# A change to a kernel

A Trainium2 kernel in raw Bass. Each change is traced through the code before it is run; then its result is given, and at the end why.

## The inputs

From the reference program:

~~~python
D_MODEL = 1024
BATCH = 1
SEQ = 512
DEPTH = 1
DEC_BATCH = 8
DEC_SEQ = 4
PAST_LEN = 512
PAGE_SIZE = 128
MIX_WIDTH = D_MODEL
HG_HEADS = 4
HG_DIM = (MIX_WIDTH // 2) // HG_HEADS
HG_WIDTH = HG_HEADS * HG_DIM
HG_CHUNK = 32
MB_HEADS = 8
MB_DIM = (MIX_WIDTH - HG_WIDTH) // MB_HEADS
MB_WIDTH = MB_HEADS * MB_DIM
MB_BLOCK = 256
MB_TOPK = 3
MB_QBLK = 64
IN_WIDTHS = (HG_WIDTH, HG_WIDTH, HG_WIDTH, HG_WIDTH, MB_WIDTH, MB_WIDTH, MB_WIDTH)
IN_PROJ = sum(IN_WIDTHS)
MEM_LEN = 256
XA_HEADS = 4
XA_DIM = D_MODEL // XA_HEADS
N_GROUPS = 4
EXP_PER_GROUP = 8
N_EXPERTS = N_GROUPS * EXP_PER_GROUP
EXP_TOPK = 2
D_EXPERT = D_MODEL
MOE_BLK = 128
RMS_EPS = 1e-6
kernel_name = 'hymba_hgrn2_moba_hmoe_step'
~~~

## The kernel

This version passes the check below. Parts that the changes do not touch are left out, as marked.

~~~python
from contextlib import ExitStack
import numpy as np
import concourse.bass as bass
from concourse import mybir
F32 = mybir.dt.float32
U32 = mybir.dt.uint32
I32 = mybir.dt.int32
ACT = mybir.ActivationFunctionType
ALU = mybir.AluOpType
AX = mybir.AxisListType.X
P = 128
D = 1024
KC = D // P
SEQ = 512
NT = SEQ // P
NB, NQ = 8, 4
NS = NB * NQ
TOK = SEQ + NS
TILES = [(i, P) for i in range(NT)] + [(NT, NS)]
# ... lines 20 to 24 left out
PAST = NPG * PAGE
# ... lines 26 to 28 left out
NE = NG * EPG
# ... lines 30 to 34 left out
NEG = -1e30
def constants():
# ... lines 37 to 60 left out
    sb = np.full((P, PAST + 2 * NS), NEG)
    sb[:, :PAST] = -slope[:, None] * (PAST + q[:, None] - np.arange(PAST)[None])
    for g in range(2):
        for k in range(NS):
            ok = (k // NQ == 4 * g + b) & (k % NQ <= q)
            sb[:, PAST + NS * g + k] = np.where(ok, -slope * (q - k % NQ), NEG)
    c["c_sbias"] = sb
# ... lines 68 to 73 left out
OUTS = [("y_prompt", (1, SEQ, D)), ("y_sample", (NB, NQ, D)), ("hg_prompt", (1, 1, HG, HD, HD)),
# ... lines 75 to 79 left out
WBLOCKS = [("w_in", IN[n], n) for n in ("mk", "hf", "hq", "mq", "mv", "hg", "hi")] + \
# ... lines 81 to 83 left out
WPOS = {n: i for i, (_, _, n) in enumerate(WBLOCKS)}
LAST_HALF = [NT] + list(range(NT))
X1_HALF = [0, 1, 2, 3, NT]
CROSS_ORDER = [("XS", 0), ("XS", 1), ("XPT", 0), ("XS", 2), ("XOT", 0), ("XPT", 1), ("XS", 3), ("XOT", 1),
# ... lines 88 to 94 stand in the diff
    jobs = []
    def add(eng, *name):
        jobs.append((name, eng))
    def turned(what, tiles):
        for i, _ in tiles:
            add("A", what, i, 0)
            add("V", what, i, 1)
    def all_of(eng, what, numbers=range(5)):
        for n in numbers:
# ... lines 104 to 107 left out
    for i, _ in TILES:
        turned("hT", TILES[i:i + 1])
# ... lines 110 to 112 left out
    add("A", "hf", "rows")
    all_of("A", "hf")
    add("A", "hq", "rows")
    all_of("V", "hq")
    add("A", "mq", "rows")
# ... lines 118 to 131 left out
    turned("memT", TILES[:MT])
# ... lines 133 to 149 left out
    def keys_turned(what, b, engines="AVAV"):
        for c in range(4):
            add(engines[c], what, b, c)
    keys_turned("KT", 0, "AAAA")
    keys_turned("KT", 1)
    add("A", "o", NT)
# ... lines 156 to 163 stand in the diff
    add("V", "x1", 0, 2)
    keys_turned("KT", 4)
    add("A", "Pt", 0)
    add("V", "Ptn", 0)
    keys_turned("KT", 5)
    add("A", "Os", 0)
    add("V", "x1", 0, 3)
    keys_turned("KT", 6)
    add("V", "OsT", 0)
    keys_turned("KT", 7)
# ... lines 174 to 188 left out
    def first_half(what, samples):
        for i, _ in TILES:
# ... lines 191 to 198 left out
    add("A", "xq", 0, "rows")
    add("V", "xq", 0, 3)
    add("A", "xq", 0, 4)
    add("A", "xq", 1, "rows")
# ... lines 203 to 233 left out
class Banks:
    def __init__(self, nc, psum, sem):
        self.psum = psum
# ... lines 237 to 263 left out
        self.sem, self.n = sem, 0
# ... lines 265 to 270 left out
def step_kernel(nc, a):
    with ExitStack() as ctx:
        def sb(name, shape, dt=F32):
            return ctx.enter_context(nc.sbuf_tensor(name, shape, dt))
        def sem(name):
            return ctx.enter_context(nc.semaphore(name))
        ring = sb("ring", [P, 12, 2, D])
        r_x = sb("r_x", [P, 5 * D])
        r_h = sb("r_h", [P, KC * TOK])
        r_mix = sb("r_mix", [P, KC * TOK])
        r_c = sb("r_c", [P, 16 * TOK])
        spare = sb("spare", [P, 2 * D])
        gain = spare[:, 0:D]
        ident = sb("ident", [P, P])
        maskd = spare[:, D:D + SEQ]
        early = sb("early", [P, 2400])
        masks = sb("masks", [P, NS])
        bsel = sb("bsel", [P, NB])
        gcol = sb("gcol", [P, 2, KC])
        mvs = spare[0:NS, D + SEQ:2 * D]
        srows = sb("srows", [P, P])
        before = sb("before", [P, P])
        ones = sb("ones", [P, P])
        iota = sb("iota", [P, P])
        tokid = sb("tokid", [P, 5])
        steps = sb("steps", [P, 8])
        lbl = sb("lbl", [P, 2, HG])
# ... lines 298 to 306 stand in the diff
        dl = sb("dl", [P, HG, NCH + NB])
        stat = sb("stat", [P, 4, 2 * NT])
        table = sb("table", [P, NBLK // 2], U32)
        atts = sb("atts", [P, HG * NS])
        slot_tok = sb("slot_tok", [P, NBLK])
        slot_gate = sb("slot_gate", [P, NBLK])
        ovi = sb("ovi", [1, 1 + XBLK], I32)
        gates = sb("gates", [P, 2, 5])
        psum_t = ctx.enter_context(nc.psum_tensor("psum", [P, 8, 512], F32))
        psum = [psum_t[:, n, :] for n in range(8)]
        tok_rows = nc.dram_tensor("tok_rows", [TOK, D], F32, kind="Internal").ap()
# ... lines 318 to 332 left out
        xr = part(r_x, 0, 5, D)
        hT = part(r_h, 0, KC, TOK)
        mixT = part(r_mix, 0, KC, TOK)
        hn = [part(r_c, D * n, D) for n in range(2)]
# ... lines 337 to 419 left out
        sel = [part(early, TOK * (1 + u), TOK) for u in range(2)]
# ... lines 421 to 429 left out
        ys = [part(r_c, 3072 + 512 * n, 512) for n in range(2)]
        he = [part(r_c, 8 * TOK + 512 * n, 512) for n in range(2)]
        h2 = [part(r_c, 8 * TOK + 1024 + 512 * n, 512) for n in range(2)]
        late_ys = [part(r_c, 6400 + 512 * u, 512) for u in range(2)]
        late_sel = [part(r_c, 6400 + 1024 + TOK * u, TOK) for u in range(2)]
        yout = [part(r_c, at, D) for at in (0, D, 2 * D, 8 * TOK, 8 * TOK + D)]
        J = Banks(nc, psum, sem)
        x_in = [sem(f"x{i}_in") for i in range(5)]
        gain0_in, gain_in = sem("gain0_in"), sem("gain_in")
        const_in = sem("const_in")
        ident_in = sem("ident_in")
        w_in = [sem(f"wslot{n}_in") for n in range(2)]
# ... lines 442 to 444 left out
        k_in = [sem(f"k{n}_in") for n in range(3)]
        v_in = sem("v_in")
        xk_in = [sem(f"xk{n}_in") for n in range(3)]
        xv_in = sem("xv_in")
        xr_in = [sem(f"xr{n}_in") for n in range(2)]
        rtw_in = sem("router_weights_in")
        rooted = sem("rooted")
        normed = sem("normed")
# ... lines 453 to 459 left out
        qx_done = sem("qx_done")
# ... lines 461 to 463 left out
        xr_new = sem("xr_new")
        first_in = {n: sem(f"moe_first_w{n}_in") for n in (2, 3)}
# ... lines 466 to 470 left out
        sel_made, sum_full, sum_free = sem("selections_made"), sem("sums_full"), sem("sums_free")
        late_sel_made, late_sum_full, late_sum_free = (sem(f"late_{n}") for n in ("selections_made", "sums_full", "sums_free"))
        out_mk, out_mv, out_s, out_memv = (sem(f"out_{n}") for n in ("mk", "mv", "s", "memv"))
        out_memk = [sem(f"out_memk{n}") for n in range(2)]
        out_s0 = [sem(f"out_s0_{n}") for n in range(2)]
        rows_out = [sem(f"rows{n}_out") for n in range(2)]
        a_step, v_step, p_step = sem("act_step"), sem("dve_step"), sem("pool_step")
        wm_in = [sem(f"moe_place{p}_in") for p in range(8)]
        up_used, down_used = sem("moe_up_weights_used"), sem("moe_down_weights_used")
        xg_in = sem("xg_in")
        xt_full, xt_free = sem("xt_full"), sem("xt_free")
        up_exp, up_free = sem("up_exp"), sem("up_free")
        ht_full, ht_free = sem("ht_full"), sem("ht_free")
        y_free = sem("y_free")
        dve_moe = sem("dve_moe_steps")
        fin_out = sem("fin_out")
# ... lines 487 to 494 left out
        y_rows = a["y_prompt"].rearrange("b (i p) d -> p (b i) d", p=P)
        y_samp = a["y_sample"].rearrange("b t d -> (b t) d")
        def rows(i):
            return P if i < NT else NS
        def tok(i):
            return slice(P * i, P * i + rows(i))
        last = {"hf": ("hf", 4), "hq": ("hq", 4), "mk": ("mk", 4), "mq": ("mq", 4), "mv": ("mv", 4),
                "hi": ("hi", 4), "hg": ("hg", 4)}
        for n in range(2):
            last[f"o{n}"] = ("x1", n, NT)
            last[f"xk{n}"] = ("mem", n, 1)
            last[f"xv{n}"] = ("mem", 2 + n, 1)
            last[f"xq{n}"] = ("xq", n, 4)
            last[f"xo{n}"] = ("x2", n, (NT, LAST_HALF[-1])[n])
        w_moe = [a["w1"][0], a["w3"][0], a["w2"][0]]
        def moe_place(p):
            if p in (2, 3):
                return part((r_h, r_mix)[p - 2], 0, 4, D)
            q = p if p < 2 else p - 2
            return ring[:, 2 * q:2 * q + 2, :, :].rearrange("p a b n -> p (a b) n")
# ... lines 515 to 521 left out
        pairs_of_rows = {2: (part(r_c, 2048, 2, D), part(spare, 0, 2, D)),
                         3: (part(r_c, 8 * TOK, 2, D), part(r_c, 8 * TOK + 2 * D, 2, D))}
# ... lines 524 to 527 left out
        def moe_chunk(r, e):
            m, q = (r % 2, r // 2) if r < 4 else (2, r - 4)
            return w_moe[m][e][512 * q:512 * (q + 1), :].rearrange("(p a) n -> p a n", a=4)
        def load_pages(eng, pages, dst, pool_name, b, s):
            for j in range(NPG):
                src = a[pool_name][0][bass.ds(pages[b][j], 1)].rearrange("a r h d -> (a r) (h d)")
                eng.dma_start(dst[:, j, :], src).then_inc(s, 16)
        @block.sync
        def _(sp):
            for i in range(NT):
                sp.dma_start(xr[:, i, :], x_rows[:, i, :]).then_inc(x_in[i], 16)
                if i == 0:
                    sp.dma_start(gain[:, :], a["g_mix"].to_broadcast([P, D])).then_inc(gain0_in, 16)
            sp.dma_start(xr[0:NS, NT, :], x_samp).then_inc(x_in[NT], 16)
            def weights(tag):
                n = WPOS[tag]
                name, col, _ = WBLOCKS[n]
                if n >= 2:
                    J.wait_filled(sp, *last[WBLOCKS[n - 2][2]])
                src = a[name][0].rearrange("(k p) n -> p k n", p=P)[:, :, 512 * col:512 * (col + 1)]
                if tag == "mk":
                    sp.dma_start(wslot[n % 2][:, 0:KC // 2, :], src[:, 0:KC // 2, :]).then_inc(w_first_in, 16)
                    sp.dma_start(wslot[n % 2][:, KC // 2:, :], src[:, KC // 2:, :]).then_inc(w_in[n % 2], 16)
                    return
                sp.dma_start(wslot[n % 2], src).then_inc(w_in[n % 2], 16)
# ... lines 553 to 569 left out
            sp.wait_ge(qx_done, 1)
# ... lines 571 to 579 left out
            J.wait_filled(sp, "KT", 0, 3)
            key_pages(3)
            J.wait_filled(sp, "KT", 1, 3)
# ... lines 583 to 585 left out
            for b in (5, 6, 7):
                J.wait_filled(sp, "KT", b - 3, 3)
# ... lines 588 to 602 left out
            for r in range(2, 6):
                sp.dma_start(moe_place(r + 2), moe_chunk(r, int(r < 4))).then_inc(wm_in[r + 2], 16)
            sp.wait_ge(out_mv, 32)
            sp.wait_ge(out_memv, 16)
            for n in range(2):
                sp.dma_start(pairs_of_rows[2][n], moe_chunk(2, 0)[:, 2 * n:2 * n + 2, :]).then_inc(first_in[2], 16)
            J.wait_filled(sp, "XOsT", 1, 1)
            sp.dma_start(moe_place(3), moe_chunk(1, 1)).then_inc(wm_in[3], 16)
            def slot_of(half):
                J.wait_filled(sp, *last[f"xo{half}"])
                r = WPOS[f"xo{half}"] % 2
                sp.dma_start(moe_place(r), moe_chunk(r, 0)).then_inc(wm_in[r], 16)
            def behind_output(i):
                J.wait_filled(sp, "x2", 1, i)
                sp.dma_start(first_row(3, i), moe_chunk(3, 0)[:, i, :]).then_inc(first_in[3], 16)
# ... lines 618 to 624 left out
            sp.dma_start(moe_place(2), moe_chunk(0, 1)).then_inc(wm_in[2], 16)
            def up_first(b, n):
                for r in range(2):
                    p = up_block(n, r) % 8
                    if n == 2 and isinstance(b, int):
# ... lines 630 to 632 left out
                    sp.dma_start(moe_place(p), moe_chunk(r, b + n)).then_inc(wm_in[p], 16)
            def up_second(b, n):
                for r in range(2, 4):
                    p = up_block(n, r) % 8
                    sp.wait_ge(up_used, 4 * b + (4 * n - 5 + r))
                    sp.dma_start(moe_place(p), moe_chunk(r, b + n)).then_inc(wm_in[p], 16)
            def down_weights(b, n):
                for q in range(2):
# ... lines 641 to 643 left out
                    sp.dma_start(moe_place(p), half).then_inc(wm_in[p], 16)
# ... lines 645 to 651 left out
            down_weights(NE - 4, 1)
            up_first(NE - 4, 3)
            up_second(NE - 4, 3)
            down_weights(NE - 4, 2)
# ... lines 656 to 666 stand in the diff
                            ex = sp.value_load(ovi[0:1, bass.ds(2 * j + (u + 1), 1)], min_val=0, max_val=NE - 1)
# ... lines 668 to 676 stand in the diff
            for n, (buf, name) in enumerate(CONSTS):
                if n == 1:
                    pool.wait_ge(x_in[NT], 16)
                full = buf[:, :] if len(buf.shape) == 2 else buf[:, :, :].rearrange("p a b -> p (a b)")
# ... lines 681 to 685 left out
            pool.wait_ge(normed, 5)
# ... lines 687 to 689 left out
            pool.dma_start(gain[:, :], a["g_mem"].to_broadcast([P, D])).then_inc(gain_in, 16)
# ... lines 691 to 694 left out
            pool.wait_ge(normed, 7)
            pool.dma_start(gain[:, :], a["g_cross"].to_broadcast([P, D])).then_inc(gain_in, 16)
# ... lines 697 to 700 left out
            for n in range(2):
                pool.wait_ge(out_s0[n], 16)
                pool.dma_start(xr[:, 2 * n:2 * n + 2, :], x_rows[:, 2 * n:2 * n + 2, :]).then_inc(xr_in[n], 16)
            pool.wait_ge(out_s, 16)
            pool.dma_start(xr[0:NS, NT, :], x_samp).then_inc(xr_in[1], 16)
# ... lines 706 to 733 left out
            pool.dma_start(gain[:, :], a["g_final"].to_broadcast([P, D])).then_inc(gain_in, 16)
            for c in range(2, NE // 2):
                gather(c)
            pool.wait_ge(ov_routed, 1)
# ... lines 738 to 743 stand in the diff
            st = Steps(a_step)
            def rstd_root(n, src, width, out_junk):
                r = src.shape[0]
                st.did(act.activation(out_junk, src, ACT.Square, accum_out=ss[0:r, n:n + 1]))
                st.settle(act)
                act.activation(y0[0:r, n:n + 1], ss[0:r, n:n + 1], ACT.Abs_reciprocal_sqrt, scale=1.0 / width, bias=EPS)\
                    .then_inc(rooted, 1)
            def norm_root(n, src, junk=None):
                r = src.shape[0]
                rstd_root(n, src, D, hn[n % 2][0:r, :] if junk is None else junk)
            def evac(out, *name, view=None):
                J.wait_filled(act, *name)
                src = J.bank(*name)
                J.empties(act.activation(out, view(src) if view else src, ACT.Copy), *name)
            def sample_rows(*what):
                evac(srows[:, :], *what, "rows", view=lambda s: s[:, 0:P])
            def turned(what, i):
                evac(hT[:, 0:4, tok(i)], what, i, 0,
                     view=lambda s: s.rearrange("p (k t) -> p k t", k=4)[:, :, 0:rows(i)])
            def rows_evac(dst, what, i):
# ... lines 764 to 767 left out
                for n in range(4):
                    ins = act.activation(dst[0:NS, P * n:P * (n + 1)], J.bank(what, i)[NS * n:NS * (n + 1), 0:P], ACT.Copy)
                J.empties(ins, what, i)
            for i, r in TILES:
# ... lines 772 to 774 left out
                norm_root(i, xr[0:r, i, :])
# ... lines 776 to 848 left out
            for i, r in TILES:
                J.wait_filled(act, "hg", i)
                out, src = (gh[:, i, :], J.bank("hg", i)) if i < NT else (ghs, J.bank("hg", i)[:, 0:P])
                act.activation(out, src, ACT.Exp, scale=-1.0).then_inc(exped, 1)
# ... lines 853 to 872 left out
            def head_squares(i):
                J.wait_filled(act, "o", i)
                act.wait_ge(o_gated, i + 1)
                src = J.bank("o", i)
# ... lines 877 to 886 left out
            def probs(p, n):
                act.wait_ge(s_share, 2 * NT * p + n + 1)
                x = pb[n % 2][n // 2]
                act.activation(x, x, ACT.Copy, scale=stat[:, 3, n:n + 1]).then_inc(s_prob, 1)
# ... lines 891 to 933 left out
            act.activation(hy0[:, 0:NT, :], hss[:, 0:NT, :], ACT.Abs_reciprocal_sqrt, scale=1.0 / HD, bias=EPS).then_inc(o_root, 1)
# ... lines 935 to 937 left out
            def keys_turned(b):
                if b >= 2:
                    act.wait_ge(sc_full, b // 2)
                for c in (range(4) if b == 0 else (0, 2)):
                    evac(kT[b % 2][:, c, :], "KT", b, c)
# ... lines 943 to 957 left out
            act.activation(hy0[:, NT, 0:1], hss[:, NT, 0:1], ACT.Abs_reciprocal_sqrt, scale=1.0 / HD, bias=EPS).then_inc(o_root, 1)
# ... lines 959 to 1052 left out
            for n, i in enumerate(LAST_HALF):
                x, y, row = xr[0:rows(i), i, :], slice(12 + n, 13 + n), hn[n % 2][0:rows(i), :]
# ... lines 1055 to 1057 left out
                st.did(act.activation(row, x, ACT.Square, accum_out=ss[0:rows(i), y]))
                turned("h3T", i)
                st.settle(act)
                act.activation(y0[0:rows(i), y], ss[0:rows(i), y], ACT.Abs_reciprocal_sqrt, scale=1.0 / D, bias=EPS)\
                    .then_inc(rooted, 1)
                act.wait_ge(scaled, n + 1)
                st.did(act.activation(row, x, ACT.Copy, scale=nt[0:rows(i), 2, y]))
                st.settle(act)
                act.dma_start(tok_rows[P * i:P * i + rows(i), :], row).then_inc(rows_out[n % 2], 16)
# ... lines 1067 to 1069 left out
            def rows_turned(j):
                act.wait_ge(xt_full, j + 1)
                for k in range(4):
                    ins = act.activation(xT[:, 4 + k, :], psum[1][:, P * k:P * (k + 1)], ACT.Copy, scale=gcol[:, 1, 4 + k:5 + k])
                ins.then_inc(xt_free, 1)
            def gate_exp(j, c):
# ... lines 1076 to 1078 left out
                    act.wait_ge(up_free, 2 * j + (c - 1))
                act.activation(he[u], psum[2 + 2 * u], ACT.Exp, scale=-1.0).then_inc(up_exp, 1)
            def down(j, c, late=False):
                u = c % 2
# ... lines 1083 to 1089 stand in the diff
                gate_exp(j, 1)
                rows_turned(j + 1)
                down(j, 0)
            rows_turned(0)
# ... lines 1094 to 1099 left out
            act.wait_ge(ov_routed, 1)
            n_ov = act.value_load(ovi[0:1, 0:1], min_val=0, max_val=XBLK)
            gate_exp(NE // 2 - 1, 0)
            down(NE // 2 - 1, -1)
# ... lines 1104 to 1109 stand in the diff
                        rows_turned(j)
# ... lines 1111 to 1120 stand in the diff
            act.wait_ge(out_memk[0], 16)
            act.wait_ge(out_memk[1], 16)
            act.wait_ge(out_memv, 16)
            act.wait_ge(out_s0[0], 16)
            act.wait_ge(out_s0[1], 16)
        @block.vector
        def _(dve):
# ... lines 1128 to 1131 left out
            def evac(out, *name, view=None):
                J.wait_filled(dve, *name)
                src = J.bank(*name)
                J.empties(dve.tensor_copy(out, view(src) if view else src), *name)
# ... lines 1136 to 1140 left out
            def norm_scale(n, src, out):
                r = src.shape[0]
                dve.wait_ge(rooted, n + 1)
                y = refined(y0[0:r, n:n + 1], ss[0:r, n:n + 1], D, [nt[0:r, k, n:n + 1] for k in range(3)], 1)
                dve.scalar_tensor_tensor(out=out, in0=src, scalar=y, in1=gain[0:r, :], op0=ALU.mult, op1=ALU.mult)\
                    .then_inc(normed, 1)
            def turned(what, i):
                evac(hT[:, 4:8, tok(i)], what, i, 1,
                     view=lambda s: s.rearrange("p (k t) -> p k t", k=4)[:, :, 0:rows(i)])
            dve.wait_ge(gain0_in, 16)
            for i, r in TILES:
                norm_scale(i, xr[0:r, i, :], hn[i % 2][0:r, :])
# ... lines 1153 to 1182 left out
            def decayed(h):
# ... lines 1184 to 1213 left out
                if h == 3:
                    dve.wait_ge(gain_in, 16)
# ... lines 1216 to 1255 left out
            def sample_queries_apart():
# ... lines 1257 to 1263 left out
                ins.then_inc(qx_done, 1)
# ... lines 1265 to 1313 left out
            def softmax_stats(src, col, sem_max, n=1):
                dve.tensor_reduce(stat[:, 1, col:col + n], src, AX, ALU.max, negate=True).then_inc(sem_max, 1)
            def probs(p, col, sem_exp, count, sem_prob):
                dve.wait_ge(sem_exp, count)
# ... lines 1318 to 1375 left out
            def keys_turned(b):
                if b >= 2:
                    dve.wait_ge(sc_full, b // 2)
                for c in (1, 3):
                    evac(kT[b % 2][:, c, :], "KT", b, c)
            def sample_probs(g):
# ... lines 1382 to 1384 left out
                dve.tensor_tensor(sx[:, 0:PAST], sbias[:, 0:PAST], psum[6], ALU.add).then_inc(sc_free, 1)
# ... lines 1386 to 1405 left out
            def add_rows(tag, half, i):
                J.wait_filled(dve, tag, half, i)
                x = xr[0:rows(i), i, 512 * half:512 * (half + 1)]
# ... lines 1409 to 1415 left out
            def first_half(what, meanwhile):
                for i, _ in TILES:
# ... lines 1418 to 1420 left out
            def cross_norm(n):
                i = X1_HALF[n]
                norm_scale(7 + n, xr[0:rows(i), i, :], hnx[n % 2][0:rows(i), :])
            keys_turned(1)
            gate_applied(NT)
            for n in range(8):
# ... lines 1427 to 1434 stand in the diff
            dve.wait_ge(xr_in[1], 32)
            add_rows("x1", 0, 2)
            keys_turned(4)
            new_probs_turned(0)
            keys_turned(5)
            add_rows("x1", 0, 3)
            keys_turned(6)
            out_turned(0)
            keys_turned(7)
# ... lines 1444 to 1447 left out
            dve.wait_ge(gain_in, 32)
# ... lines 1449 to 1505 left out
            ins.then_inc(qx_done, 1)
# ... lines 1507 to 1625 left out
            dve.tensor_scalar(table[:, 0:NE // 2], psum[6][:, 0:NE // 2], float(NONE), None, ALU.add).then_inc(routed, 1)
# ... lines 1627 to 1695 left out
            def selections(j, out, made):
                for u in range(2):
                    slot = bass.ds(2 * j + u, 1)
                    dve.tensor_scalar(out[u], toks, slot_tok[:, slot], slot_gate[:, slot], ALU.is_equal, ALU.mult).then_inc(made, 1)
            def sample_rows_added(bank):
                for c in range(4):
                    x = xr[0:NS, NT, :].rearrange("p (h c n) -> p h c n", h=2, c=4)[:, :, c, :]
                    ins = dve.tensor_tensor(x, x, psum_t[NS * c:NS * (c + 1), bank:bank + 2, 0:P], ALU.add)
                return ins
            def rows_added(i, bank):
                x = xr[:, i, :]
                return dve.tensor_tensor(x, x, psum_t[:, bank:bank + 2, :].rearrange("p a n -> p (a n)"), ALU.add)
            def sums_added(j, full, free, before):
                for n, (i, bank) in enumerate(PIECES):
                    dve.wait_ge(full, 5 * j - before + (n + 1))
                    (sample_rows_added(bank) if i == NT else rows_added(i, bank)).then_inc(free, 1)
            def rows_turned(j):
                dve.wait_ge(xt_full, j + 1)
                dve.tensor_tensor(xT[:, 0:4, :], psum[0].rearrange("p (k t) -> p k t", k=4),
                                  gcol[:, 1, 0:4].unsqueeze(2).to_broadcast([P, 4, P]), ALU.mult).then_inc(xt_free, 1)
            def gated_product(j, c):
# ... lines 1717 to 1723 left out
                dve.tensor_tensor(he[u], he[u], psum[2 + 2 * u], ALU.mult).then_inc(dve_moe, 1)
# ... lines 1725 to 1727 left out
                dve.tensor_tensor(h2[u], he[u], psum[3 + 2 * u], ALU.mult).then_inc(up_free, 1)
            def pair(j):
                gated_product(j, 0)
                sums_added(j, sum_full, sum_free, 5)
                rows_turned(j + 1)
                gated_product(j, 1)
                selections(j, sel, sel_made)
# ... lines 1735 to 1738 left out
            rows_turned(1)
            gated_product(0, 1)
            selections(0, sel, sel_made)
            with dve.Fori(1, NE // 2 - 1) as j:
# ... lines 1743 to 1752 stand in the diff
                        rows_turned(j)
                        gated_product(j, 0)
# ... lines 1755 to 1771 stand in the diff
                r = rows(i)
                pe.wait_ge(normed, ready)
                src = hn[n % 2] if rows_src is None else rows_src
                for half in range(2):
                    J.wait_free(pe, what, i, half)
                    s = J.bank(what, i, half)
                    for k in range(4):
                        ins = pe.transpose(s[:, P * k:P * k + r], src[0:r, P * (4 * half + k):P * (4 * half + k + 1)],
# ... lines 1780 to 1787 left out
            def quarters(s, i, w, lhs):
                for k in range(KC):
                    for n in range(4):
                        ins = pe.matmul(s[NS * n:NS * (n + 1), 0:P], rows_at(lhs, i)[:, k, :], w[:, k, P * n:P * (n + 1)],
                                        start=(k == 0), stop=(k == KC - 1), skip_group_check=True)
                return ins
            def features_out(what, *key, chunks=range(5), rows_at=0):
                w = weights(what if not key else f"xq{key[0]}")
                for c in chunks:
                    if c == rows_at:
                        J.wait_free(pe, what, *key, "rows")
                        J.fills(quarters(J.bank(what, *key, "rows"), NT, w, hT), what, *key, "rows")
# ... lines 1800 to 1804 left out
                    else:
                        J.wait_emptied(pe, what, *key, "rows")
# ... lines 1807 to 1885 left out
            for h in range(HG):
                ins = pe.matmul(J.bank("kds")[NS * h:NS * (h + 1), 0:P], fk[:, h, SEQ:TOK], ident[:, :], start=True, stop=True,
                                skip_group_check=True)
# ... lines 1889 to 2005 left out
            def keys_turned(b):
                pe.wait_ge(k_in[b % 3], 16 * NPG * (b // 3 + 1))
                for c in range(4):
                    J.wait_free(pe, "KT", b, c)
                    for j in range(NPG):
                        ins = pe.transpose(J.bank("KT", b, c)[:, P * j:P * (j + 1)], kbuf[b % 3][:, j, P * c:P * (c + 1)],
                                           ident[:, :])
                    J.fills(ins, "KT", b, c)
            def scores(b0):
                if b0 == 4:
                    pe.wait_ge(sc_free, 1)
                J.wait_emptied(pe, "KT", b0 + 1, 2)
                J.wait_emptied(pe, "KT", b0 + 1, 3)
                for b in (b0, b0 + 1):
                    for c in range(4):
                        ins = pe.matmul(psum[6][32 * c:32 * c + 32, :], qxm[:, c, b, :], kT[b % 2][:, c, :],
                                        start=(b % 4 == 0), stop=(b % 4 == 3), skip_group_check=True)
                ins.then_inc(sc_full, 1)
            def new_scores(g):
                J.wait_free(pe, "Sn", g)
                for b in range(4 * g, 4 * g + 4):
                    for c in range(4):
                        ins = pe.matmul(J.bank("Sn", g)[32 * c:32 * c + 32, 0:NS], qxm[:, c, b, :], mkT[:, c, SEQ:TOK],
                                        start=(b % 4 == 0), stop=(b % 4 == 3), skip_group_check=True)
# ... lines 2030 to 2039 left out
            def sample_out(g):
# ... lines 2041 to 2046 left out
                ins = pe.matmul(s, ptn[0:NS, :], mvs[0:NS, :], start=True, stop=True, skip_group_check=True)
                for j in range(NPG):
                    for b in range(4):
                        ins = pe.matmul(s[32 * b:32 * b + 32, :], turned[:, j, b], vbuf[b][:, j, :],
                                        start=False, stop=True, skip_group_check=True)
# ... lines 2052 to 2061 left out
                turn("h2T", X1_HALF[n], 7 + n, 8 + n, hnx[n % 2])
            keys_turned(0)
            keys_turned(1)
            sample_heads_out()
# ... lines 2066 to 2078 stand in the diff
            new_scores(0)
            rows_summed(0, 2)
            keys_turned(4)
            probs_turned(0)
            keys_turned(5)
            sample_out(0)
            rows_summed(0, 3)
            keys_turned(6)
            out_turned(0)
            scores(4)
            keys_turned(7)
            scores(6)
# ... lines 2091 to 2106 left out
            def first_half(what, wtag, lhs, meanwhile, samples):
                w = weights(f"{wtag}0")
                for i, _ in TILES:
# ... lines 2110 to 2189 left out
            def mem_out(g):
# ... lines 2191 to 2193 left out
                for half in range(2):
                    J.wait_free(pe, "XOs", g, half)
                    for j in range(MT):
                        for b in range(4):
                            ins = pe.matmul(J.bank("XOs", g, half)[32 * b:32 * b + 32, :], turned[:, j, b],
                                            xvbuf[b][:, j, 512 * half:512 * (half + 1)], start=(j == 0), stop=(j == MT - 1),
                                            skip_group_check=True)
# ... lines 2201 to 2212 left out
            pe.wait_ge(qx_done, 2)
# ... lines 2214 to 2292 left out
            def every_fourth(src, k):
                four = src[:, 4 * P * (k // 4):4 * P * (k // 4 + 1)]
                return four.rearrange("t (p a) -> t a p", a=4)[:, k % 4, :]
            def rows_turned(j):
                pe.wait_ge(xg_in, 16 * j + 16)
                for k in range(KC):
                    ins = pe.transpose(psum[k // 4][:, P * (k % 4):P * (k % 4 + 1)], every_fourth(xg, k), ident[:, :])
                ins.then_inc(xt_full, 1)
            def up(b, at, c, inside={}, late=False):
                j, u = b + at if at else b, c % 2
                if c == 0:
                    pe.wait_ge(xt_free, 2 * j + 2)
                if reused(j, c):
                    pe.wait_ge(up_free, 2 * j + (c - 1))
                for q in range(2):
                    for m in range(2):
                        first = isinstance(j, int) and (j, c, q) == (0, 0, 1)
                        if first:
                            pe.wait_ge(first_in[2 + m], (32, 64)[m])
                        else:
                            r = 2 * q + m
                            if late:
                                place, count = r, 32 * j + (16 * c - 112)
                            elif isinstance(j, int) and (j, c) == (0, 0):
                                place, count = r, 16
                            else:
                                place, count = filled(b, at, 6 * c - 4 + r)
                            pe.wait_ge(wm_in[place], count)
                        for kk in range(4):
                            k = 4 * q + kk
                            for half in range(2):
                                ins = pe.matmul(psum[2 + 2 * u + m][CAP * half:CAP * (half + 1), :],
                                                xT[:, k, CAP * u:CAP * (u + 1)],
                                                (first_row(2 + m, kk) if first else moe_place(place)[:, kk, :])
                                                [:, 512 * half:512 * (half + 1)],
                                                start=(k == 0), stop=(k == KC - 1), skip_group_check=True)
# ... lines 2329 to 2357 stand in the diff
                first = isinstance(j, int) and 2 * j + c == 0
                pe.wait_ge(up_free, 2 * j + (c + 1))
                if not first:
                    pe.wait_ge(ht_free, 2 * j + c)
                for n in range(4):
                    ins = pe.transpose(psum[6][:, P * n:P * (n + 1)], every_fourth(h2[u], n), ident[:, :])
                ins.then_inc(ht_full, 1)
                pe.wait_ge(ht_free, 2 * j + (c + 1))
                if not first:
# ... lines 2367 to 2378 stand in the diff
                                            moe_place(place)[:, kk, 512 * half:512 * (half + 1)],
                                            start=(k == 0), stop=(k == KC - 1), skip_group_check=True)
                    ins.then_inc(down_used, 1)
            def pair(b, at):
                j = b + at if at else b
                up(b, at, 0)
                down(b, at, -1)
                up(b, at, 1, pieces(j))
                pe.wait_ge(sum_free, 5 * j - 1)
                rows_turned(j + 1)
                pe.wait_ge(sum_free, 5 * j)
                down(b, at, 0)
            def slot_tables():
                ohr = rt["ohr"].rearrange("p (k i n) -> p k i n", k=2, i=5)
                for name, ready, at in (("ohb", slots_placed, 0), ("oha", slots_gated, 64)):
                    ohs = rt[name].rearrange("p (k i n) -> p k i n", k=2, i=5)
                    pe.wait_ge(ready, 1)
                    for k in range(2):
                        for i, r in TILES:
                            for half in range(2):
                                ins = pe.matmul(psum[7][CAP * half:CAP * (half + 1), at:at + NBLK], ohr[0:r, k, i, :], ohs[0:r, k, i, :],
                                                start=(k == 0 and i == 0), stop=(k == 1 and i == NT), skip_group_check=True)
                ins.then_inc(slots_tabled, 1)
            rows_turned(0)
            up(-1, 1, 0)
            slot_tables()
            up(-1, 1, 1)
# ... lines 2406 to 2408 left out
            with pe.Fori(1, NE // 2 - 2, 2) as b:
                for at in range(2):
                    pair(b, at)
# ... lines 2412 to 2424 stand in the diff
                        for u in range(2):
                            up(j, 0, u, late=True)
                            down(j, 0, u, late=True)
                        pe.wait_ge(late_sel_made, 2 * j - (NE - 2))
                        pe.wait_ge(y_free, 2 * j + 2)
                        for n, (i, bank) in enumerate(PIECES):
                            if n in DRAINED:
# ... lines 2432 to 2443 stand in the diff
def kernel(**inputs):
    import concourse.bacc as bacc
    from concourse.bass_utils import run_bass_kernel_spmd
    nc = bacc.Bacc("TRN2", target_bir_lowering=False, num_devices=1)
    arrays = {name: np.ascontiguousarray(inputs[name]) for name in INS}
    arrays["g_final"] = arrays["g_final"].reshape(1, D)
# ... lines 2450 to 2456 left out
    return tuple(r.results[0][name] for name, _ in OUTS)
~~~

## The check

Each version is built for the chip and then run in the instruction-level simulator with its race detector on. The run must end, and the outputs must be finite and agree with the reference within bounds. A version can fail by a data race, a semaphore race, a deadlock, NaN or inf, wrong values, a read of memory that it has not written, or a refusal by the build. The simulator fills memory that was never written with NaN and refuses most reads of bytes that still belong to an earlier tile. The race detector takes semaphore waits and drains, with what follows from them, as order. Queue order serves between TensorE's matmuls and transposes, except in the row-tile case below; on another engine it does not order a compute instruction's write after an earlier compute instruction's read, whatever the distance. It also counts as data races, when nothing orders them, two engines on one PSUM bank and 32-partition quadrant, reads included; two matmuls from different row tiles of one tiling mode into one bank and quadrant; and two Pool instructions in which different Q7 cores both read or both write the same 16 partitions, the cores being counted from each operand's start partition. A wait on an engine's compute instruction covers its earlier compute instructions. Most reads of SBUF or PSUM bytes last written under another tensor's name are refused, padding included.

## Change 1, to the kernel above

~~~diff
--- before.py
+++ after.py
@@ -88,7 +88,7 @@
                ("XPT", 2), ("XPT", 3), ("XOT", 2), ("XOT", 3)]
 PIECES = [(0, 0), (NT, 6), (1, 6), (2, 0), (3, 6)]
 DRAINED = {2: 2, 4: 3}
-LAST_BANKS = [0, 2, 4, 6, 0]
+LAST_SUMS = [(NT, 0), (0, 2), (1, 4), (2, 6), (3, 0)]
 BANKS = (0, 1, 2, 3, 4, 5, 7)
 RING = len(BANKS)
 def plan_jobs():
@@ -156,8 +156,8 @@
     all_of("A", "hgT", range(NT))
     all_of("V", "Us", range(8))
     add("V", "x1", 0, 0)
+    keys_turned("KT", 2)
     add("V", "x1", 0, 1)
-    keys_turned("KT", 2)
     add("A", "hgT", NT)
     keys_turned("KT", 3)
     add("V", "Sn", 0)
@@ -298,9 +298,9 @@
         lb = sb("lb", [P, HG])
         omlb = sb("omlb", [P, HG])
         ghn = sb("ghn", [P, HD])
-        ss = sb("ss", [P, 22])
-        y0 = sb("y0", [P, 22])
-        nt = sb("nt", [P, 4, 22])
+        ss = sb("ss", [P, 27])
+        y0 = sb("y0", [P, 27])
+        nt = sb("nt", [P, 4, 27])
         hss = sb("hss", [P, 5, HG])
         hy0 = sb("hy0", [P, 5, HG])
         hnt = nt[:, :, 0:5 * HG].rearrange("p k (i h) -> p k i h", h=HG)
@@ -656,11 +656,21 @@
             for q in range(2):
                 p = down_block(NE - 1, q) % 8
                 sp.wait_ge(down_used, 2 * (NE - 3) + q + 1)
-                sp.dma_start(moe_place(p), moe_chunk(4 + q, NE - 1)).then_inc(wm_in[p], 16)
+                if q == 0:
+                    sp.dma_start(moe_place(p), moe_chunk(4, NE - 1)).then_inc(wm_in[p], 16)
+                    continue
+                for kk in range(4):
+                    sp.dma_start(moe_place(p)[:, kk, :], moe_chunk(5, NE - 1)[:, kk, :]).then_inc(wm_in[p], 16)
+            def rows_stored(first):
+                for n, (i, _) in enumerate(LAST_SUMS):
+                    sp.wait_ge(normed, first + n + 1)
+                    sp.dma_start(y_rows[:, i, :] if i < NT else y_samp, yout[i][0:rows(i), :]).then_inc(fin_out, 16)
+            rows_stored(12)
             sp.wait_ge(ov_routed, 1)
             n_ov = sp.value_load(ovi[0:1, 0:1], min_val=0, max_val=XBLK)
             with sp.If(n_ov > 0):
                 sp.wait_ge(down_used, 2 * NE)
+                sp.wait_ge(fin_out, 80)
                 with sp.Fori(0, XBLK // 2) as j:
                     with sp.If(2 * j < n_ov):
                         for u in range(2):
@@ -668,9 +678,8 @@
                             sp.wait_ge(down_used, 4 * j + (2 * NE + 2 * u))
                             for r in range(6):
                                 sp.dma_start(moe_place(r), moe_chunk(r, ex)).then_inc(wm_in[r], 16)
-            for i, r in TILES:
-                sp.wait_ge(normed, 13 + i)
-                sp.dma_start(y_rows[:, i, :] if i < NT else y_samp, yout[i][0:r, :]).then_inc(fin_out, 16)
+                rows_stored(17)
+                sp.wait_ge(fin_out, 160)
             sp.wait_ge(fin_out, 80)
         @block.gpsimd
         def _(pool):
@@ -738,6 +747,7 @@
             n_ov = pool.value_load(ovi[0:1, 0:1], min_val=0, max_val=XBLK)
             for c in range(NE // 2, NBLK // 2):
                 with pool.If(n_ov > 2 * c - NE):
+                    pool.wait_ge(fin_out, 80)
                     gather(c)
         @block.scalar
         def _(act):
@@ -1083,7 +1093,8 @@
                 act.wait_ge(ht_full, 2 * j + (c + 1))
                 act.activation(heT[u].rearrange("p c t -> p (c t)"), psum[6], ACT.Copy).then_inc(ht_free, 1)
                 act.wait_ge(down_used, 4 * j + 2 * (c + 1))
-                act.activation((late_ys if late else ys)[u], psum[7], ACT.Copy).then_inc(y_free, 1)
+                last = isinstance(j, int) and 2 * j + c == NE - 1
+                act.activation((late_ys if late or last else ys)[u], psum[7], ACT.Copy).then_inc(y_free, 1)
             def pair(j):
                 gate_exp(j, 0)
                 down(j, -1)
@@ -1104,6 +1115,12 @@
             gate_exp(NE // 2 - 1, 1)
             down(NE // 2 - 1, 0)
             down(NE // 2 - 1, 1)
+            def last_roots(first, new):
+                for n, (i, _) in enumerate(LAST_SUMS):
+                    act.wait_ge(xr_new, new(n))
+                    rstd_root(first + n, xr[0:rows(i), i, :], D, yout[i][0:rows(i), :])
+            act.activation(nt[0:1, 3, 20:21], ss[0:1, 0:1], ACT.Abs_reciprocal_sqrt)
+            last_roots(17, lambda n: n + 1)
             with act.If(n_ov > 0):
                 with act.Fori(NE // 2, NBLK // 2) as j:
                     with act.If(2 * j - NE < n_ov):
@@ -1111,10 +1128,7 @@
                         for u in range(2):
                             gate_exp(j, u)
                             down(j, u, late=True)
-            act.activation(nt[0:1, 3, 20:21], ss[0:1, 0:1], ACT.Abs_reciprocal_sqrt)
-            for i, r in TILES:
-                act.wait_ge(xr_new, i + 1)
-                rstd_root(17 + i, xr[0:r, i, :], D, yout[i][0:r, :])
+                last_roots(22, lambda n: 6)
             act.wait_ge(out_mk, 32)
             act.wait_ge(out_mv, 32)
             act.wait_ge(out_s, 16)
@@ -1427,8 +1441,8 @@
                 sample_states(n)
             dve.wait_ge(xr_in[0], 16)
             add_rows("x1", 0, 0)
+            keys_turned(2)
             add_rows("x1", 0, 1)
-            keys_turned(2)
             sample_heads_normed()
             keys_turned(3)
             sample_probs(0)
@@ -1743,10 +1757,25 @@
                 pair(j)
             n_ov = dve.value_load(ovi[0:1, 0:1], min_val=0, max_val=XBLK)
             j = NE // 2 - 1
+            sums_added(j, sum_full, sum_free, 5)
             gated_product(j, 0)
-            sums_added(j, sum_full, sum_free, 5)
             gated_product(j, 1)
-            selections(j, sel, sel_made)
+            selections(j, [sel[0], late_sel[1]], sel_made)
+            dve.wait_ge(gain_in, 48)
+            dve.wait_ge(sum_free, 5 * (NE // 2))
+            def last_sum_added(n):
+                i, bank = LAST_SUMS[n]
+                dve.wait_ge(sum_full, 5 * (NE // 2) + n + 1)
+                (rows_added(i, bank) if i < NT else sample_rows_added(bank)).then_inc(xr_new, 1)
+            def last_scaled(first, n):
+                i = LAST_SUMS[n][0]
+                norm_scale(first + n, xr[0:rows(i), i, :], yout[i][0:rows(i), :])
+            last_sum_added(0)
+            for n in range(5):
+                if n < 4:
+                    last_sum_added(n + 1)
+                dve.wait_ge(xr_new, n + 1)
+                last_scaled(17, n)
             with dve.If(n_ov > 0):
                 with dve.Fori(NE // 2, NBLK // 2) as j:
                     with dve.If(2 * j - NE < n_ov):
@@ -1755,17 +1784,10 @@
                         gated_product(j, 1)
                         selections(j, late_sel, late_sel_made)
                         sums_added(j, late_sum_full, late_sum_free, 5 * (NE // 2))
-            dve.wait_ge(gain_in, 48)
-            dve.wait_ge(sum_free, 5 * (NE // 2 - 1))
-            def last_sum_added(i):
-                dve.wait_ge(sum_full, 5 * (NE // 2 - 1) + i + 1)
-                (rows_added(i, LAST_BANKS[i]) if i < NT else sample_rows_added(LAST_BANKS[i])).then_inc(xr_new, 1)
-            last_sum_added(0)
-            for i, r in TILES:
-                if i < NT:
-                    last_sum_added(i + 1)
-                dve.wait_ge(xr_new, i + 1)
-                norm_scale(17 + i, xr[0:r, i, :], yout[i][0:r, :])
+                        dve.wait_ge(late_sum_free, 5 * j - 5 * (NE // 2 - 1))
+                dve.tensor_copy(nt[0:1, 3, 21:22], nt[0:1, 3, 20:21]).then_inc(xr_new, 1)
+                for n in range(5):
+                    last_scaled(22, n)
         @block.tensor
         def _(pe):
             def turn(what, i, n, ready, rows_src=None):
@@ -2066,13 +2088,13 @@
             for i in range(NT):
                 turn_heads(i)
             sample_states(range(8))
-            pe.wait_ge(qx_done, 1)
-            scores(0)
             J.wait_emptied(pe, "OT", NT - 1)
             J.wait_emptied(pe, "hgT", NT - 1)
             rows_summed(0, 0)
+            keys_turned(2)
+            pe.wait_ge(qx_done, 1)
+            scores(0)
             rows_summed(0, 1)
-            keys_turned(2)
             turn_heads(NT)
             keys_turned(3)
             scores(2)
@@ -2329,29 +2351,29 @@
                         ins.then_inc(up_used, 1)
                         if 2 * q + m in inside:
                             inside[2 * q + m]()
-            def sums(i, bank, src, of):
-                for e in range(2):
+            def sums(i, bank, src, of, experts=(0, 1), start=0, stop=1):
+                for e in experts:
                     for half in range(2):
                         rr = slice(CAP * half, CAP * (half + 1))
                         if i < NT:
                             ins = pe.matmul(psum[bank + half], of[e][rr, P * i:P * (i + 1)], src[e][rr, :],
-                                            start=(e == 0), stop=(e == 1), skip_group_check=True)
+                                            start=(e == start), stop=(e == stop), skip_group_check=True)
                             continue
                         for c in range(4):
                             ins = pe.matmul(psum[bank + half][NS * c:NS * (c + 1), 0:P], of[e][rr, SEQ:TOK], src[e][rr, P * c:P * (c + 1)],
-                                            start=(e == 0), stop=(e == 1), skip_group_check=True)
+                                            start=(e == start), stop=(e == stop), skip_group_check=True)
                 return ins
-            def sums_of(j, n):
+            def sums_of(j, n, experts):
                 i, bank = PIECES[n]
                 if n == 0:
                     pe.wait_ge(sel_made, 2 * j)
-                    pe.wait_ge(y_free, 2 * j)
+                    pe.wait_ge(y_free, 2 * j + (len(experts) - 2))
                 if n in DRAINED:
                     pe.wait_ge(sum_free, 5 * j - 5 + DRAINED[n])
-                sums(i, bank, ys, sel).then_inc(sum_full, 1)
-            def pieces(j):
+                sums(i, bank, ys, sel, experts, 0, experts[-1]).then_inc(sum_full, 1)
+            def pieces(j, experts=(0, 1)):
                 def these(*numbers):
-                    return lambda: [sums_of(j, n) for n in numbers]
+                    return lambda: [sums_of(j, n, experts) for n in numbers]
                 return {0: these(0, 1), 1: these(2), 2: these(3, 4)}
             def down(b, at, c, late=False):
                 j, u = b + at if at else b, c % 2
@@ -2367,12 +2389,14 @@
                     pe.wait_ge(y_free, 2 * j + c)
                 for q in range(2):
                     if late:
-                        place, count = 4 + q, 32 * j + (16 * c - 112)
+                        place, count = 4 + q, 32 * j + (16 * c - (112, 64)[q])
                     else:
                         place, count = filled(b, at, (6 * c + 6 if c < 1 else 8) + q)
-                    pe.wait_ge(wm_in[place], count)
+                    last = isinstance(j, int) and (2 * j + c, q) == (NE - 1, 1)
                     for kk in range(4):
                         k = 4 * q + kk
+                        if last or kk == 0:
+                            pe.wait_ge(wm_in[place], count + 16 * kk)
                         for half in range(2):
                             ins = pe.matmul(psum[7][CAP * half:CAP * (half + 1), :],
                                             heT[u][:, k % 4, CAP * (k // 4):CAP * (k // 4 + 1)],
@@ -2412,13 +2436,27 @@
             j = NE // 2 - 1
             pe.wait_ge(ov_routed, 1)
             n_ov = pe.value_load(ovi[0:1, 0:1], min_val=0, max_val=XBLK)
-            up(j, 0, 0)
+            up(j, 0, 0, pieces(j, (0,)))
+            pe.wait_ge(sum_free, 5 * j)
             down(j, 0, -1)
-            up(j, 0, 1, pieces(j))
-            pe.wait_ge(sum_free, 5 * j)
+            up(j, 0, 1)
             down(j, 0, 0)
             down(j, 0, 1)
+            last_ys, last_sel = [ys[1], ys[0], late_ys[1]], [sel[1], sel[0], late_sel[1]]
+            def last_sums(n, experts):
+                i, bank = LAST_SUMS[n]
+                return sums(i, bank, last_ys, last_sel, experts, 0, 2)
+            pe.wait_ge(sel_made, NE)
+            pe.wait_ge(y_free, NE - 1)
+            last_sums(0, (0, 1))
+            last_sums(1, (0, 1))
+            pe.wait_ge(y_free, NE)
+            for n in range(5):
+                if n == 4:
+                    pe.wait_ge(xr_new, 1)
+                last_sums(n, (2,) if n < 2 else (0, 1, 2)).then_inc(sum_full, 1)
             with pe.If(n_ov > 0):
+                pe.wait_ge(xr_new, 5)
                 with pe.Fori(NE // 2, NBLK // 2) as j:
                     with pe.If(2 * j - NE < n_ov):
                         rows_turned(j)
@@ -2432,12 +2470,6 @@
                                 pe.wait_ge(late_sum_free, 5 * j - 5 * (NE // 2) + DRAINED[n])
                             sums(i, bank, late_ys, late_sel).then_inc(late_sum_full, 1)
                         pe.wait_ge(late_sum_free, 5 * j - 5 * (NE // 2 - 1))
-            pe.wait_ge(sel_made, NE)
-            pe.wait_ge(y_free, NE)
-            for i, _ in TILES:
-                if i == NT:
-                    pe.wait_ge(xr_new, 1)
-                sums(i, LAST_BANKS[i], ys, sel).then_inc(sum_full, 1)
 INS = ["x_prompt", "x_sample", "state_hgrn", "cache_moba_k", "cache_moba_v", "cache_mem_k", "cache_mem_v", "page_table",
        "mem_prompt", "g_mix", "w_in", "hg_lb", "hg_norm", "w_out", "g_cross", "g_mem", "w_xq", "w_xk", "w_xv", "w_xo",
        "g_ffn", "w_grp", "b_grp", "w_exp", "b_exp", "w1", "w3", "w2", "g_final"]
~~~

### Trace

1. Hunks in diff order.
 - `LAST_SUMS` replaces `LAST_BANKS`: tile NT on bank 0, tiles 0 to 3 on banks 2, 4, 6, 0.
 - Job plan: KT 2 moves between x1 (0,0) and x1 (0,1).
 - `ss`, `y0` and `nt` grow from 22 to 27 columns.
 - SP: the last down chunk goes in four row DMAs on one `wm_in[p]`; `rows_stored(12)` comes before the overflow `If`, `rows_stored(17)` inside it; `fin_out` gains waits at 80 and 160.
 - Pool: a `fin_out` wait before each late gather.
 - ACT: expert 31 goes to `late_ys[1]`; `last_roots(17)`, then `last_roots(22)` in the `If`.
 - DVE: KT 2 moved; the j = 15 sums moved before `gated_product(j, 0)`; `late_sel[1]` for expert 31; final sums and norms before the `If`, norms again inside it.
 - PE: KT 2 moved before `scores(0)`; `sums` takes experts; pieces of j = 15 cover one expert; row-wise waits for the last down chunk; `last_sums` over three experts.

2. Does moving KT 2 before `scores(0)` deadlock? The evacuations of KT 2 wait for `sc_full` 1, which `scores(0)` raises after PE has filled all four KT 2 banks. With seven ring banks, counting Us 0..7 as jobs 0..7, x1 (0,0) is 8 and KT 2 is 9..12. Their banks were held by Us 2..5, which DVE empties in `sample_states` before `add_rows("x1", 0, 0)`. No KT 2 bank needs a KT 2 evacuation. x1 (0,1) is job 13 and follows Us 6. Plan, PE order and DVE order agree. `qx_done` was already waited for by PE before `rows_summed(0, 0)`, so its increment does not depend on what follows. This place closes.

3. Space. The large tensors are 98304 + 20480 + 17408 + 17408 + 34816 + 8192 + 9600 = 206208 bytes. The small ones come to about 5.8 KB, taking NBLK as 48, giving about 212040, or some 212230 with rounding to 32 bytes. The SBUF page of the Trainium skill leaves about 208 KiB = 212992. NBLK is not printed; its table occupies columns 64 to 64+NBLK and another 0 to NBLK, so at most 64 and 160 more bytes. It fits.

4. Columns and norm counts. `last_roots(17)` fills columns 17..21 and raises `rooted` to 18..22; `norm_scale` waits for 18..22. The second pass uses 22..26 against `rooted` 23..27. `normed` stood at 12 before, as the old `13 + i` shows; `rows_stored(12)` waits for 13..17 and `rows_stored(17)` for 18..22. These agree. `nt[0:1, 3, 20:21]` is written by ACT before its roots, which DVE waits for before its `tensor_copy`.

5. The j = 15 pieces on PE. `up(15, 0, 0, pieces(j, (0,)))` sums expert 28 alone, with `y_free` at least 2*15 - 1 = 29, which covers ys[0] of expert 28. `sel_made` at 30 is met by `selections(14)`. Banks 6 and 7 are used before `down(j, 0, -1)`, and `pe.wait_ge(sum_free, 5 * j)` = 75 stands between. DVE runs `sums_added(15)` before `gated_product(15, 0)`, while `up(15, 0, 0)` needs nothing from that product. No cycle. Expert 29 stays in ys[1] and sel[1]; expert 30 goes to ys[0] and sel[0], whose old readers are done; expert 31 goes to late_ys[1] and late_sel[1]. The last sums therefore cover 29, 30 and 31.

6. How high do `sum_full` and `sum_free` climb? Per pair, `sums_added(j, sum_full, sum_free, 5)` waits for `5 * j - before + (n + 1)`.
 - j = 1: `sum_full` 1..5, `sum_free` ends at 5.
 - j = 7: 31..35, ends at 35.
 - j = 15: 71..75, ends at 75.

 The loop is `dve.Fori(1, NE // 2 - 1)`, j = 1..14, plus the unrolled j = 15; NE = 4*8 = 32. That is 15 passes of 5. PE agrees: `Fori(1, NE // 2 - 2, 2)` with two `at` values covers 1..14, then 15, and waits for `sum_free` 5*15 = 75.

7. The new DVE lines after `selections`: `dve.wait_ge(sum_free, 5 * (NE // 2))`, which is 80. Does anything raise `sum_free` past 75? `last_sum_added` increments `xr_new`. The late sums increment `late_sum_free`, and they follow this wait anyway. The removed lines waited for `5 * (NE // 2 - 1)` = 75, the true total. Could an omitted line add five? With five more, the wait of `sums_added(1)` for `sum_full` 1..5 and PE's `sum_free` 5*j would no longer mean pair j, and the printed old wait fixes the base at 75. So DVE stops here for ever.

8. The next line has the same offset: `dve.wait_ge(sum_full, 5 * (NE // 2) + n + 1)` asks for 81..85. PE raises 75 by pieces and five more by `last_sums`, 80 in all; the fifth waits for `xr_new` 1, which DVE raises only after 81. So even past the first wait, the second is unmeetable. ACT then stalls in `last_roots` on `xr_new` 1, SP in `rows_stored(12)` on `normed` 13, and PE before n = 4. The stall does not depend on n_ov.

9. The four row DMAs. All add 16 to one semaphore while in flight together, and PE waits for `count + 16 * kk` with kk = 0..3. The DMA page says that a wait for an intermediate total on a semaphore shared by DMAs in flight can be met by later DMAs' engine increments before the earlier data has landed. Nothing separates the four issues, so this is a possible semaphore race on kk = 0, 1, 2. The late count for place 5 is consistent with 48 extra.

10. Remaining places. `last_sums` on banks 0 to 3 starts after the `up_free` and `sum_free` waits; bank 6 after `y_free` 32. Late PE work waits for `xr_new` 5, and late gathers and weights for `fin_out` 80. These look ordered.

11. Weighing. Two faults stand: the shared semaphore of step 9, which depends on completion order and on how the detector counts DMA increments, and the counts of steps 7 and 8, off by five on every schedule. The second stops the run with certainty, so the forecast is a hang with DVE waiting for `sum_free` 80 while it stays at 75; a semaphore race is the second candidate.

Verdict before the run: it deadlocks (chance of passing: 3 in 100).

### Result

The version failed with a semaphore race.

~~~text
SemaphoreRace: PE (I-7722) waits for semaphore $192 moe_place5_in >= 384, which can be met by SP (I-960) (incremented it to 384) and also by SP (I-963) (incremented it to 432): on hardware the wait may pass after either.
~~~

## Trying a fix

Step 9: on `moe_place5_in`, PE I-7722 waits for 384, reached by SP I-960 or by I-963's 432. Rows 1 to 3 need semaphores of their own, and the late count its old offset. The waits of steps 7 and 8 must return to 75 and 76..80.

~~~diff
--- before.py
+++ after.py
@@ -477,4 +477,5 @@
         a_step, v_step, p_step = sem("act_step"), sem("dve_step"), sem("pool_step")
         wm_in = [sem(f"moe_place{p}_in") for p in range(8)]
+        last_row_in = [sem(f"moe_last_row{n}_in") for n in range(1, 4)]
         up_used, down_used = sem("moe_up_weights_used"), sem("moe_down_weights_used")
         xg_in = sem("xg_in")
@@ -661,5 +662,6 @@
                     continue
                 for kk in range(4):
-                    sp.dma_start(moe_place(p)[:, kk, :], moe_chunk(5, NE - 1)[:, kk, :]).then_inc(wm_in[p], 16)
+                    row_in = wm_in[p] if kk == 0 else last_row_in[kk - 1]
+                    sp.dma_start(moe_place(p)[:, kk, :], moe_chunk(5, NE - 1)[:, kk, :]).then_inc(row_in, 16)
             def rows_stored(first):
                 for n, (i, _) in enumerate(LAST_SUMS):
@@ -1763,8 +1765,8 @@
             selections(j, [sel[0], late_sel[1]], sel_made)
             dve.wait_ge(gain_in, 48)
-            dve.wait_ge(sum_free, 5 * (NE // 2))
+            dve.wait_ge(sum_free, 5 * (NE // 2 - 1))
             def last_sum_added(n):
                 i, bank = LAST_SUMS[n]
-                dve.wait_ge(sum_full, 5 * (NE // 2) + n + 1)
+                dve.wait_ge(sum_full, 5 * (NE // 2 - 1) + n + 1)
                 (rows_added(i, bank) if i < NT else sample_rows_added(bank)).then_inc(xr_new, 1)
             def last_scaled(first, n):
@@ -2390,5 +2392,5 @@
                 for q in range(2):
                     if late:
-                        place, count = 4 + q, 32 * j + (16 * c - (112, 64)[q])
+                        place, count = 4 + q, 32 * j + (16 * c - 112)
                     else:
                         place, count = filled(b, at, (6 * c + 6 if c < 1 else 8) + q)
@@ -2396,6 +2398,8 @@
                     for kk in range(4):
                         k = 4 * q + kk
-                        if last or kk == 0:
-                            pe.wait_ge(wm_in[place], count + 16 * kk)
+                        if kk == 0:
+                            pe.wait_ge(wm_in[place], count)
+                        elif last:
+                            pe.wait_ge(last_row_in[kk - 1], 16)
                         for half in range(2):
                             ins = pe.matmul(psum[7][CAP * half:CAP * (half + 1), :],
~~~

The waits for rows 1 to 3 now each count one DMA on a semaphore of its own, and place 5 ends at 384, so the late wait of 400 for j = 16 fits. DVE's waits of 75 and 76..80 match what is raised, which removes the stall hidden behind the race. New risks are three more semaphores against the 256 on the core, of which some are reserved, and a fault in the final sums or the second norm pass, which the run may not have reached. Neither looks likely. Chance of passing: 82 in 100.

The patched version passed the check.

The run confirms that separate row semaphores remove the race, and that with DVE's waits at 75 and 76 to 80 the kernel ends with right values; the patched version was not run on a chip. It cures both faults and gives up nothing of the row-wise arrival. No run tested the DVE hunks alone, and the late wait of 400 is tested only if the inputs give an `n_ov` above 0.

## Why change 1 failed

The rule is on the DMA page of the Trainium skill: engines finish independently, so a later DMA in flight can fill an earlier one's count. A chip would be harmed: PE could multiply by a row only partly landed (not run here). One DMA and one wait for the chunk protected the kernel before. The second fault's rule: a wait above all that can be raised before it never passes.

The trace in hindsight. Steps 9 and 11 weighed the race too low. Step 9 found the cause but called it "a possible semaphore race", and step 11 ranked it below the hang because it "depends on completion order and on how the detector counts DMA increments". Four DMAs with no wait between them already leave the wait for `kk` = 0 ambiguous, whatever order they finish in.

The order of events was printed too. PE meets these waits in `down(j, 0, 1)`, before `last_sums`. Nothing there needs DVE to pass `dve.wait_ge(sum_free, 5 * (NE // 2))`, and a hang shows only once the engines have stopped.

The counts of steps 6 to 8 hold. That hang is a second, real fault, which no run shows alone. The patched version does not have it: it waits for `5 * (NE // 2 - 1)`, and for that plus `n + 1`.

To carry over. When one DMA is split into several on the same semaphore, check whether any wait asks for less than the total of all those in flight. Such a wait is a semaphore race unless each increment that it leaves out is ordered after the wait, or after the increments that it counts. Here neither held, and the wait came before a hang that lay later on the waiting engine's path.
